# A change to a kernel

A Trainium2 kernel in Tile. Each change is traced through the code before it is run; then its result is given, and at the end why.

## The inputs

From the reference program:

~~~python
D_MODEL = 2048
BATCH = 1
SEQ = 512
DEPTH = 1
D_MIX = D_MODEL
ATT_WIDTH = D_MIX // 2
ATT_HEADS = 16
ATT_HEAD_DIM = ATT_WIDTH // ATT_HEADS
DILATED_PATTERNS = ((128, 1), (512, 4), (2048, 16))
GLA_WIDTH = D_MIX - ATT_WIDTH
GLA_HEADS = 4
GLA_KEY_WIDTH = GLA_WIDTH // 2
GLA_DK = GLA_KEY_WIDTH // GLA_HEADS
GLA_DV = GLA_WIDTH // GLA_HEADS
GLA_GATE_RANK = 16
GLA_GATE_NORM = 16.0
GLA_CHUNK = 64
REL_BUCKETS = 32
REL_MAX_DIST = 1024
EPS = 1e-6
NEG_INF = -1e30
PROJ_SIZES = (ATT_WIDTH, ATT_WIDTH, ATT_WIDTH, ATT_WIDTH,
              GLA_KEY_WIDTH, GLA_KEY_WIDTH, GLA_WIDTH, GLA_WIDTH,
              GLA_GATE_RANK, GLA_GATE_RANK)
PROJ_COLS = int(sum(PROJ_SIZES))
PROJ_SPLITS = [int(s) for s in np.cumsum(PROJ_SIZES)[:-1]]
kernel_name = "hybrid_dilated_attn_gla_block"
_drawn_inputs = setup_inputs
def setup_inputs(seed: int = 0) -> dict:
    key = jax.random.key(seed)
    ks = jax.random.split(key, 14)
    f32 = jnp.float32
    x = jax.random.normal(ks[0], (BATCH, SEQ, D_MODEL), f32)
    c = jax.random.normal(ks[1], (BATCH, D_MODEL), f32)
    w_cond = jax.random.normal(ks[2], (DEPTH, D_MODEL, 3 * D_MODEL), f32) * (0.5 * D_MODEL ** -0.5)
    b_cond = jax.random.normal(ks[3], (DEPTH, 3 * D_MODEL), f32) * 0.02
    w_in = jax.random.normal(ks[4], (DEPTH, D_MODEL, PROJ_COLS), f32) * (D_MODEL ** -0.5)
    gla_gate_up_fwd = jax.random.normal(ks[5], (DEPTH, GLA_GATE_RANK, GLA_KEY_WIDTH), f32) * (GLA_GATE_RANK ** -0.5)
    gla_gate_bias_fwd = jax.random.normal(ks[6], (DEPTH, GLA_KEY_WIDTH), f32) * 0.01
    gla_gate_up_bwd = jax.random.normal(ks[7], (DEPTH, GLA_GATE_RANK, GLA_KEY_WIDTH), f32) * (GLA_GATE_RANK ** -0.5)
    gla_gate_bias_bwd = jax.random.normal(ks[8], (DEPTH, GLA_KEY_WIDTH), f32) * 0.01
    gla_norm_gain = 1.0 + 0.02 * jax.random.normal(ks[9], (DEPTH, GLA_WIDTH), f32)
    rel_bias = jax.random.normal(ks[10], (REL_BUCKETS, ATT_HEADS), f32) * 0.5
    w_out = jax.random.normal(ks[11], (DEPTH, D_MIX, D_MODEL), f32) * (D_MIX ** -0.5)
    final_gain = 1.0 + 0.02 * jax.random.normal(ks[12], (D_MODEL,), f32)
    return {"x": x, "c": c, "w_cond": w_cond, "b_cond": b_cond, "w_in": w_in,
            "gla_gate_up_fwd": gla_gate_up_fwd, "gla_gate_bias_fwd": gla_gate_bias_fwd,
            "gla_gate_up_bwd": gla_gate_up_bwd, "gla_gate_bias_bwd": gla_gate_bias_bwd,
            "gla_norm_gain": gla_norm_gain, "rel_bias": rel_bias, "w_out": w_out,
            "final_gain": final_gain}
def setup_inputs(seed=0):
    import zlib
    import numpy as np
    out = dict(_drawn_inputs(seed))
    spreads = {}
    factors = {'b_cond': 3.817,
     'gla_gate_up_fwd': 3.991,
     'gla_gate_bias_fwd': 49.709,
     'gla_gate_up_bwd': 3.325,
     'gla_gate_bias_bwd': 42.043,
     'gla_norm_gain': 29.018,
     'rel_bias': 5.499,
     'final_gain': 8.358}
    for name, (base, spread) in spreads.items():
        noise = np.random.default_rng([zlib.crc32(name.encode()), seed]).standard_normal(out[name].shape)
        drawn = base * np.exp(spread * noise) if base else spread * noise
        out[name] = __import__('jax').numpy.asarray(drawn.astype(out[name].dtype))
    for name, factor in factors.items():
        out[name] = (out[name] * factor).astype(out[name].dtype)
    return out
~~~

## The kernel

This version passes the check below. Parts that the changes do not touch are left out, as marked.

~~~python
import heapq
from contextlib import ExitStack, nullcontext
import numpy as np
import concourse.bass as bass
import concourse.tile as tile
from concourse import mybir
from concourse._compat import with_exitstack
F32 = mybir.dt.float32
F32R = mybir.dt.float32r
I32 = mybir.dt.int32
AF = mybir.ActivationFunctionType
ALU = mybir.AluOpType
PSUM = bass.MemoryType.PSUM
DRAM = bass.MemoryType.DRAM
P = 128
S = 512
D = 2048
KT = D // P
# ... lines 19 to 23 left out
NREL = 2 * S - 1
# ... lines 25 to 28 left out
def _units():
# ... lines 30 to 36 left out
    return {
        "sa": (r(O_AV, 1024), 1),
        "sb": (r(O_GQ) + qk(0, 1), 1),
        "qk2": (qk(2, 3), 2),
        "qk4": (qk(4, 5), 2),
        "qk6": (qk(6, 7), 2),
        "lr": (r(O_LR, 32), 16),
        "gk": (r(O_GK), 2),
        "gv0": (r(O_GV), 2),
        "gv1": (r(O_GV + 512), 2),
        "ag0": (r(O_AG), 2),
        "ag1": (r(O_AG + 512), 2),
        "gg0": (r(O_GG), 2),
        "gg1": (r(O_GG + 512), 2),
# ... lines 51 to 60 left out
def _runs():
    bucket = _t5_bucket(np.arange(-(S - 1), S))
    seen, at = np.unique(bucket, return_index=True)
    seen = seen[np.argsort(at)]
    runs = []
    for j in range(2):
        cols = np.arange(512 * j, min(512 * j + 512, NREL))
        part = []
        for b, v in enumerate(seen):
            c = cols[bucket[cols] == v] - 512 * j
            if len(c):
                assert len(c) == c[-1] + 1 - c[0]
                if len(c) == 1 and part and part[-1][3]:
                    part[-1][1] = c[0] + 1
                else:
                    part.append([c[0], c[-1] + 1, b, len(c) == 1])
        k = len(part) // 2
        runs.append([[tuple(int(v) for v in r) for r in h] for h in (part[:k], part[k:])])
    return [int(v) for v in seen], runs
BUCKETS, RUNS = _runs()
NREL_B = len(BUCKETS)
E = mybir.EngineType
# ... lines 83 to 96 stand in the diff
    after = {n: [] for n in tasks}
    for n, t in tasks.items():
        for d in t[2]:
            after[d].append(n)
    at = {n: 0.0 for n in tasks}
    events = [(t, i, "", e) for i, (e, t) in enumerate(ready.items())]
    heapq.heapify(events)
    count = len(events)
    busy = dict(ready)
    waiting = {e: [n for n in tasks if tasks[n][0] == e and not left[n]] for e in ready}
    order = []
    while events:
        now, _, kind, x = heapq.heappop(events)
        if kind == "give":
            free[x] += 1
        if kind == "done":
            for n in after[x]:
                left[n] -= 1
                e = tasks[n][0]
                lat = 0.0 if tasks[x][0] == e else 0.9 if tasks[x][0] == "DMA" else 0.2
                at[n] = max(at[n], now + lat)
                if not left[n]:
                    waiting[e].append(n)
                    heapq.heappush(events, (at[n], count, "", e))
                    count += 1
        for e in ready:
            if busy[e] > now + 1e-6:
                continue
            for n in sorted(waiting[e], key=lambda n: -tasks[n][3]):
                _, dur, _, _, _, take, give = tasks[n]
                if at[n] > now + 1e-6 or (take and not free[take]):
# ... lines 128 to 132 left out
                order.append(n)
                new = [(busy[e], "", e), (busy[e], "done", n)]
                if give:
                    new.append((busy[e] + (1.5 if give == "raw" else 0.15), "give", give))
# ... lines 137 to 140 left out
    assert len(order) == len(tasks)
    return order
@with_exitstack
def block_kernel(ctx: ExitStack, tc: tile.TileContext, a: dict):
    nc = tc.nc
    cst = ctx.enter_context(tc.tile_pool(name="cst", bufs=1))
    hp = ctx.enter_context(tc.tile_pool(name="hp", bufs=2))
    wp = ctx.enter_context(tc.tile_pool(name="wp", bufs=3))
    b8 = ctx.enter_context(tc.tile_pool(name="b8", bufs=8))
    mid = ctx.enter_context(ExitStack())
    t2 = mid.enter_context(tc.tile_pool(name="t2", bufs=16))
    gp = mid.enter_context(tc.tile_pool(name="gp", bufs=2))
# ... lines 153 to 156 left out
    dp = ctx.enter_context(tc.tile_pool(name="dp", bufs=1, space=DRAM))
    ctx.enter_context(tc.manual_schedule(engines={E.PE}))
    def T2(name, dt=F32, parts=P):
        return t2.tile([parts, 512], dt, tag="t2", name=name)
    def B8(name, shape, dt=F32):
        return b8.tile([P] + shape, dt, tag="b8", name=name)
    def PJ(name):
        return pp.tile([P, 512], F32, tag="pj", bufs=5, name=name)
    def PA(name):
        return pp.tile([P, 512], F32, tag="pa", bufs=3, name=name)
    mm = nc.tensor.matmul
    tt = nc.vector.tensor_tensor
    stt = nc.vector.scalar_tensor_tensor
# ... lines 170 to 172 left out
    def three(ps, lh, ll, rh, rl, first, last, more=False):
        mm(ps, lh, rh, start=first, stop=False, skip_group_check=more)
        mm(ps, ll, rh, start=False, stop=False, skip_group_check=more)
        mm(ps, lh, rl, start=False, stop=last, skip_group_check=more)
    def const(name, shape, dt=F32):
        t = cst.tile(shape, dt, tag=name, name="c_" + name)
# ... lines 179 to 193 left out
    def RAW(name, shape):
        return wp.tile([P] + shape, F32, tag="raw", bufs=4, name=name)
    start_w = {}
    def start_load(st, k, n=1):
        raw = RAW(f"raw{st}{k}", [1024])
# ... lines 199 to 215 left out
    sel, ch, cl = (T2(n, F32R) for n in ("sel", "c_hi", "c_lo"))
    psw = PA("warm")
    pcs = [PJ(f"pc{j}") for j in range(4)]
    def warm(n):
        for _ in range(n):
            mm(psw, hot[:, :P], hot, start=True, stop=True)
    def spread(j, t, first):
        mm(pcs[j], sel[:, P * j:P * j + P], t, start=first, stop=not first)
    with tc.manual_schedule(engines=PLANNED):
# ... lines 225 to 237 left out
        act(sel[:4], cin[:, 512:], AF.Copy)
        tt(cl[:4], cin[:, :512], ch[:4].bitcast(F32), op=ALU.subtract)
        nc.vector.tensor_scalar(bcond[:, 16:32], bcond[:, 16:32], 1.0, None, op0=ALU.add)
# ... lines 241 to 246 left out
    def cond_sum(dst, w, with_, init):
        nc.vector.tensor_tensor_reduce(out=w, in0=w, in1=with_, op0=ALU.mult, op1=ALU.add,
                                       scale=1.0, scalar=init, accum_out=dst)
    grow = dp.tile([NH, 1024], F32, tag="grow", name="grow")
    rows = []
    def row_load():
        rows.extend(T2(f"bias{j}", parts=NH) for j in range(2))
        rows.append(T2("rel", parts=NH))
        nc.sync.dma_start(rows[2][:, :NREL_B], a["rel"])
        for j in range(2):
            nc.sync.dma_start(rows[j], a["row"][:, 512 * j:512 * j + 512])
    def row_part(j, i):
        t, rel, neg = rows[j], rows[2][:, :NREL_B], rows[2][:, NREL_B:2 * NREL_B]
        if (j, i) == (0, 0):
            act(neg, rel, AF.Copy, scale=-1.0)
        for lo, hi, b, single in RUNS[j][i]:
            if single:
                tt(t[:, lo:hi], t[:, lo:hi], rel[:, b:b + hi - lo], op=ALU.subtract)
            else:
                act(t[:, lo:hi], t[:, lo:hi], AF.Identity, bias=neg[:, b:b + 1])
        if i:
# ... lines 268 to 275 stand in the diff
    def fetch(i):
        if i < len(groups) and i not in raws:
# ... lines 278 to 304 stand in the diff
    def paced(dst, src, **how):
        with tc.issue_after(last["pool"]) if "pool" in last else nullcontext():
            move = nc.gpsimd.dma_start(dst, src, max_dma_last_dim=8192, **how).ins
        tc.add_manual_dep(move, last["hi"].name, mybir.DependencyInfo(
# ... lines 309 to 328 stand in the diff
        return [((q + 0.5) / n, x) for q, x in enumerate(r)]
    def split(i):
        split_hi(i)
        split_lo(i)
    def split_lo(i):
        if i in raws and i not in low:
            u, g = groups[i]
            raw = raws[i].rearrange("p k c -> p (k c)")
            hi, lo = wts[i]
            last["lo"] = tt(lo, raw, hi.bitcast(F32), op=ALU.subtract).ins
            low.add(i)
    def split_hi(i):
        if i < len(groups) and i not in wts:
# ... lines 342 to 347 stand in the diff
                dst = t[:, 0, :], t[:, 1, :]
            wts[i] = dst or (wp.tile([P, 1024], F32R, tag="whi", name=f"{u}{g}h"),
                             wp.tile([P, 1024], F32R, tag="wlo", name=f"{u}{g}l"))
            last["hi"] = act(wts[i][0], raw, AF.Copy).ins
    tasks = {}
    def task(name, eng, dur, deps, prio, fn, take=None, give=None):
        tasks[name] = (eng, dur, deps, prio, fn, take, give)
    x_of = lambda k: xt[k // 4][:, k % 4, :]
    spl, psb, vraw, vv, sqs = {}, {}, {}, {}, {}
    scale = cst.tile([P, KT], F32, tag="scale", name="scale")
    shift = cst.tile([P, KT], F32, tag="shift", name="shift")
    part = cst.tile([P, 3], F32, tag="part", name="part")
    ssum = T2("ssum")
    rstd = gp.tile([P, 512], F32, tag="g", name="rstd")
    rcol = cst.tile([P, 4], F32, tag="rcol", name="rcol")
    def sums(k, e):
        cb = cond_tiles[k, e]
        init = bcond[:, 16 + k:17 + k] if e == 0 else bcond[:, k:k + 1]
        dst = (shift if e else scale)[:, k:k + 1]
        if k == e == 0:
            to = [part[:, z:z + 1] for z in range(3)] + [dst]
            for z in range(4):
                c = slice(512 * z, 512 * z + 512)
# ... lines 371 to 373 left out
    def u_high(k):
        act(h_hi[:, k, :], x_of(k), AF.Copy, scale=scale[:, k:k + 1])
    def u_low(k):
        stt(h_lo[:, k, :], x_of(k), scale[:, k:k + 1], h_hi[:, k, :].bitcast(F32),
            op0=ALU.mult, op1=ALU.subtract)
    def square(k):
        sqs[k] = T2(f"sq{k}") if k else ssum
        act(sqs[k], x_of(k), AF.Square)
    def add_square(k):
        tt(ssum, ssum, sqs.pop(k), op=ALU.add)
    def sum_row():
        psb["row"] = PJ("pss")
        mm(psb["row"], ones, ssum, start=True, stop=True)
    def sum_col():
        psb["col"] = PJ("psc")
        for i in range(4):
            mm(psb["col"][:, i:i + 1], ssum[:, i * P:i * P + P], ones[:, 0:1], start=True, stop=True)
    def inv_rms(dst, src):
        act(dst, src, AF.Ln, bias=epst, scale=1.0 / D)
        act(dst, dst, AF.Exp, scale=-0.5)
    def scaled(k):
        stt(x_of(k), x_of(k), scale[:, k:k + 1], rstd, op0=ALU.mult, op1=ALU.mult)
    def h_high(k):
        act(h_hi[:, k, :], x_of(k), AF.Identity, bias=shift[:, k:k + 1])
    def h_low(k):
        stt(h_lo[:, k, :], x_of(k), shift[:, k:k + 1], h_hi[:, k, :].bitcast(F32),
            op0=ALU.add, op1=ALU.subtract)
    def w_high(st, k, c=slice(0, 1024)):
# ... lines 402 to 404 left out
    def w_low(st, k, c=slice(0, 1024)):
        hi, lo = spl[st, k]
        tt(lo[:, c], start_w[st, k][:, c], hi[:, c].bitcast(F32), op=ALU.subtract)
    def first_products(z, e):
        (wh, wl), hh, hl = spl["a", 0], h_hi[:, 0, :], h_lo[:, 0, :]
# ... lines 410 to 418 left out
        ps, (wh, wl), hh, hl = psb[st, j], spl[st, k], h_hi[:, k, :], h_lo[:, k, :]
# ... lines 420 to 428 left out
    def v_parts(j, g):
        src = vraw[j][:, 256 * g:256 * g + 256].rearrange("p (h e) -> p h e", h=4)
# ... lines 431 to 439 left out
        act(hi, src, AF.Copy, scale=r)
    def v_low(j, g):
        hi, lo, src, r = vps.pop((j, g))
        stt(lo, src, r, hi.bitcast(F32), op0=ALU.mult, op1=ALU.subtract)
    gla = {}
# ... lines 445 to 570 left out
    def attention(pairs):
# ... lines 572 to 578 left out
        def score(h, i):
            def go():
                if h % 8 == 0 and i == 0:
                    cat[h // 8] = B8(f"cat{h // 8}", [4, 512])
                if i == 1 and h != heads[-1]:
                    g_load(h + 1)
                qs, ks, kl, _ = stacks[h]
                q = slice(P * i, P * i + P)
                ps = PA(f"s{h}{i}")
                mm(ps, qs[:, q], ks, start=True, stop=False)
                mm(ps, qs[:, q], kl, start=False, stop=True)
                t = T2(f"p{h}{i}")
                st = sm.tile([P, 3], F32, tag="st", name=f"st{h}{i}", bufs=6)
                nc.vector.tensor_tensor_reduce(
                    out=t, in0=ps, in1=gt[h][:, P * i:P * i + 512], op0=ALU.add, op1=ALU.min,
                    scale=1.0, scalar=3e38, accum_out=st[:, 0:1])
                act(t, t, AF.Exp, bias=st[:, 0:1], scale=-1.0, accum_out=st[:, 1:2])
                nc.vector.reciprocal(st[:, 2:3], st[:, 1:2])
                if (h, i) in ((15, 2), (15, 3)):
                    act(t, t, AF.Copy, scale=st[:, 2:3])
                else:
                    last["pool"] = nc.gpsimd.tensor_scalar(t, t, st[:, 2:3], 1.0, op0=ALU.mult, op1=ALU.mult).ins
                pr_[h, i] = t
            return go
        def turn(h, i):
            def go():
                half, ii = divmod(i, 2)
                if ii == 0:
                    pt[h, half] = B8(f"pt{h}{half}", [2, 4, 256], F32R)
                t = pr_.pop((h, i))
                pk = PA(f"t{h}{i}")
                for kt in range(4):
                    nc.tensor.transpose(pk[:, kt * P:kt * P + P], t[:, kt * P:kt * P + P], ident)
                hi = pt[h, half][:, 0, :, P * ii:P * ii + P]
                lo = pt[h, half][:, 1, :, P * ii:P * ii + P]
                src = pk.rearrange("p (k q) -> p k q", k=4)
                act(hi, src, AF.Copy)
                tt(lo, src, hi.bitcast(F32), op=ALU.subtract)
            return go
        def values(h, half):
            def go():
                t = pt.pop((h, half))
                po = PA(f"o{h}{half}")
                for kt in range(4):
                    for w in range(2):
                        mm(po[:, :256], vv[h // 4][:, kt, h % 4, :], t[:, w, kt, :],
                           start=kt == 0 and w == 0, stop=kt == 3 and w == 1)
                oh = sm.tile([64, 256], F32, tag="oh", name=f"oh{h}{half}", bufs=1)
                act(oh, po[64:128, :256], AF.Copy)
                own = stacks[h][3]
                p = h // 2
                dst = cat[p // 4][own, p % 4, 256 - 256 * half:512 - 256 * half]
                tt(dst[:, ::-1], po[0:64, :256], oh, op=ALU.add)
# ... lines 632 to 646 left out
        at = [start + (q + 0.5) / len(items) * span for q in range(len(items))]
# ... lines 648 to 651 left out
    def gate_half(m, z):
        t = []
        def load():
            if m % 2 and (z or m < 12):
                t.append(two.tile([P, 1024], F32, tag="lh"[1 - z], name=f"rawg{m}{z}"))
# ... lines 657 to 661 left out
        def go():
            raw = t[0]
            with tc.issue_after(last["lo"]), tc.issue_after(masked[-1]) if masked else nullcontext():
                if z == 0:
                    cond_sum(gate0[:, m:m + 1], raw, crow[0], bcond[:, 32 + m:33 + m])
                else:
                    cond_sum(gate[:, m:m + 1], raw, crow[1], gate0[:, m:m + 1])
# ... lines 669 to 673 left out
    def shift_row():
# ... lines 675 to 682 left out
    def bias_half(m, z):
        t = []
        def load():
            t.append(two.tile([P, 1024], F32, tag="h", name=f"rawv{m}{z}") if z else RAW(f"rawv{m}{z}", [1024]))
            nc.sync.dma_start(t[0], a["wv"][m, z])
        def go():
            raw = t[0]
            with tc.issue_after(last["lo"]):
                if z == 0:
                    nc.vector.tensor_tensor_reduce(out=raw, in0=raw, in1=shb[0][:, :1024], op0=ALU.mult, op1=ALU.add,
                                                   scale=1.0, scalar=0.0, accum_out=vbias0[:, m:m + 1])
                else:
                    cond_sum(vbias[:, m:m + 1], raw, shb[0][:, 1024:], vbias0[:, m:m + 1])
# ... lines 696 to 698 left out
    def some_sums(name):
        r = [sum_work.pop(0) for _ in range(SUMS_IN.get(name, len(sum_work)))]
        n = len(r)
        loads = [(max(q - 0.8, 0.05) / n, x[0]) for q, x in enumerate(r)]
        return sorted(loads + [((q + 0.7) / n, x[1]) for q, x in enumerate(r)], key=lambda x: x[0])
    def gla_head(h):
        gq, gk = gla["q"][:, h, :], gla["k"][:, h, :]
        gv = gla[f"v{h // 2}"][:, :, 256 * (h % 2):256 * (h % 2) + 256]
        dirs = [dict(), dict()]
        pos = []
        def gates(d):
            def go():
# ... lines 711 to 722 left out
                rst = gla["rst"]
# ... lines 724 to 746 left out
        def turn(d):
            def go():
                n, x = f"{h}{d}", dirs[d]
                pk = PA("kt" + n)
                for j, c in enumerate(x["order"]):
                    nc.tensor.transpose(pk[:, j * P:j * P + P], x["ki"][:, c * P:c * P + P], ident)
                x["kit"] = T2("kit" + n)
                act(x["kit"][:, :384], pk[:, :384], AF.Copy)
            return go
        def states(d):
            def go():
                n, x = f"{h}{d}", dirs[d]
                sc, prev, x["stq"] = x["sc"], None, []
                pkv = [PA(f"kv{n}{j}") for j in range(2)]
                for j, c in enumerate(x["order"]):
                    o = 256 * (j % 2)
                    mm(pkv[j // 2][:, o:o + 256], x["kit"][:, j * P:j * P + P], gv[:, c, :],
                       start=True, stop=True)
                for j, c in enumerate(x["order"]):
                    o = 256 * (j % 2)
                    kv = pkv[j // 2][:, o:o + 256]
                    st = sm.tile([P, 256], F32, tag="stt", name=f"st{n}{j}", bufs=2)
                    if prev is None:
                        nc.vector.tensor_scalar(st, kv, sc[:, 2, c:c + 1], None, op0=ALU.mult)
                    else:
                        dc = sm.tile([P, 256], F32, tag="stt", name=f"dc{n}{j}", bufs=2)
                        nc.gpsimd.tensor_scalar(dc, prev, sc[:, 1, c:c + 1], 1.0,
                                                op0=ALU.mult, op1=ALU.mult)
                        stt(st, kv, sc[:, 2, c:c + 1], dc, op0=ALU.mult, op1=ALU.add)
                    prev = st
                    nx = c + 1 if d == 0 else c - 1
                    if j % 2 == 0:
                        sq2 = T2(f"sq{n}{j}")
                    act(sq2[:, o:o + 256], st, AF.Copy, scale=sc[:, 0, nx:nx + 1])
                    x["stq"].append((nx, sq2, o))
            return go
        def att():
            patt = []
            for d in range(2):
                pa = PA(f"att{h}{d}")
                for c in range(4):
                    cs = slice(c * P, c * P + P)
                    mm(pa[:, cs], dirs[d]["ki"][:, cs], dirs[d]["qi"][:, cs], start=True, stop=True)
                patt.append(pa)
            at = T2(f"at{h}")
            at3 = at.rearrange("p (n t) -> p n t", n=4)
            act(at, patt[1], AF.Copy)
            nc.vector.copy_predicated(at3, maskf.unsqueeze(1).to_broadcast([P, 4, P]),
                                      patt[0].rearrange("p (n t) -> p n t", n=4))
            masked.append(stt(at3, ident.unsqueeze(1).to_broadcast([P, 4, P]), 1.0, at3,
                              op0=ALU.add, op1=ALU.mult).ins)
            dirs[0]["at"] = at
        def outs(v):
            def go():
                po = PA(f"go{h}{v}")
                for c in range(4):
                    cs = slice(c * P, c * P + P)
                    terms = [(gv[:, c, v * P:v * P + P], dirs[0]["at"][:, cs])]
                    for d in range(2):
                        for nx, sq2, o in dirs[d]["stq"]:
                            if nx == c:
                                terms.append((sq2[:, o + v * P:o + v * P + P], dirs[d]["qi"][:, cs]))
                    for i, (l, r) in enumerate(terms):
                        mm(po[:, cs], l, r, start=i == 0, stop=i == len(terms) - 1)
                sq = T2(f"gsq{h}{v}")
                act(sq, po, AF.Square)
                pos.append((po, sq))
                if v == 1:
                    tt(sq, sq, pos[0][1], op=ALU.add)
            return go
        def norm():
            pn = PA(f"gn{h}")
            sq = pos[1][1]
            hi, lo = T2(f"gsh{h}", F32R), T2(f"gsl{h}", F32R)
            act(hi, sq, AF.Copy)
            tt(lo, sq, hi.bitcast(F32), op=ALU.subtract)
            mm(pn, onesr, hi, start=True, stop=False)
            mm(pn, onesr, lo, start=False, stop=True)
            r = T2(f"gr{h}")
            act(r, pn, AF.Ln, bias=epst, scale=1.0 / 256)
            act(r, r, AF.Exp, scale=-0.5)
            for v in range(2):
                m = 2 * h + v
                if m % 4 == 0:
# ... lines 831 to 839 stand in the diff
        with tc.high_priority(offset=20):
            go()
    spill = []
    def unit(name, natural, side=(), lr=None):
        side = sorted(spill + list(side) + block_sums(name), key=lambda x: x[0])
        spill[:] = [(at - 1, go) for at, go in side if at >= 1]
        side = [x for x in side if x[0] < 1]
        ps = [PJ(f"ps_{name}_{i}") for i in range(4)]
        pos, tick, ticks = 0, 0, 64
        for g in range(KT // 2):
            i0 = gi[name, g]
            split_hi(i0)
            split_hi(i0 + 1)
            for ahead in (2,) if name in SUMS_IN or name == "gg1" else (2, 3):
                fetch(i0 + ahead)
            split_lo(i0)
            hi, lo = wts[i0]
            for i in range(4):
                for kk in range(2):
                    k = 2 * g + kk
                    rh, rl = h_hi[:, k, :], h_lo[:, k, :]
                    if natural:
                        t = slice(i * P, i * P + P)
                        cw = slice(kk * 512, kk * 512 + 512)
                        three(ps[i], rh[:, t], rl[:, t], hi[:, cw], lo[:, cw], k == 0, k == KT - 1)
                    else:
                        c = slice(kk * 512 + i * P, kk * 512 + i * P + P)
                        three(ps[i], hi[:, c], lo[:, c], rh, rl, k == 0, k == KT - 1)
                    tick += 1
                    if tick % 8 == 2:
                        split_lo(i0 + 1)
                    while pos < len(side) and side[pos][0] * ticks <= tick:
                        urgent(side[pos][1])
                        pos += 1
                if lr is not None:
                    lr(4 * g + i)
        while pos < len(side):
            urgent(side[pos][1])
            pos += 1
        return ps
    def gate_evict(ps, catt, name, bias=None):
        for i in range(4):
            sg = T2(f"sg{name}{i}")
            act(sg, ps[i], AF.Silu)
            if bias is None:
                tt(catt[:, i, :], catt[:, i, :], sg, op=ALU.mult)
# ... lines 886 to 891 stand in the diff
    two = mid.enter_context(tc.tile_pool(name="two", bufs=1, reuse_waits="tile"))
    crow = {}
    def cond_half(z):
        crow[z] = two.tile([P, 1024], F32, tag="lh"[z], name=f"crow{z}")
        nc.sync.dma_start(crow[z], bass.AP(cond_row.tensor, cond_row.offset + 1024 * z, [[0, P], [1, 1024]]))
# ... lines 897 to 945 stand in the diff
    ps = unit("gg0", False, gla_head(3) + some_sums("gg0"))
    gate_evict(ps, cat[2], "g0")
    half = [slice(0, 256), slice(256, 512)]
    def part(z, c):
        return cat[z][:, :, half[c]]
    ops = {}
    def operand(name, tiles):
        ops[name] = [t.rearrange("p k (two c) -> p (k two) c", two=2) for t in tiles]
    def halves(name, z, src):
        hi, lo = (t[:, 4 * z:4 * z + 4, :] for t in ops[name])
        def go():
            act(hi, src, AF.Copy)
            tt(lo, src, hi.bitcast(F32), op=ALU.subtract)
        return go
    for n in ("A11", "S3"):
        operand(n, [B8(f"{n}{e}", [4, 512], F32R) for e in "hl"])
    def diff(z):
        d = gp.tile([P, 4, 256], F32, tag="g", name=f"diff{z}")
        tt(d, part(z, 0), part(z, 1), op=ALU.subtract)
        halves("S3", z, d)()
    def to_s1(z):
        tt(part(z, 1), part(2 + z, 1), part(z, 1), op=ALU.subtract)
    def to_s2(z):
        stt(part(z, 0), part(z, 1), -1.0, part(z, 0), op0=ALU.mult, op1=ALU.subtract)
    def to_s4(z):
        tt(part(z, 0), part(2 + z, 0), part(z, 0), op=ALU.add)
    side = [(0.05, halves("A11", 0, part(0, 0))), (0.2, halves("A11", 1, part(1, 0))),
            (0.35, lambda: diff(0)), (0.5, lambda: diff(1)),
            (0.65, lambda: to_s1(0)), (0.8, lambda: to_s2(0))]
    ps = unit("gg1", False, side + some_sums("gg1"))
    gate_evict(ps, cat[3], "g1")
# ... lines 977 to 979 left out
    op = ctx.enter_context(tc.tile_pool(name="op", bufs=1, reuse_waits="tile"))
    for e in "hl":
        t = hp.tile([P, KT, 512], F32R, tag="h", name="c_" + e)
        for z, n in enumerate(("S2", "A22", "S1", "S4")):
            ops.setdefault(n, []).append(
                t[:, 4 * z:4 * z + 4, :].rearrange("p k (two c) -> p (k two) c", two=2))
    gate_b = op.tile([P, 2048], F32, tag="gate", name="gate_b")
    def gate_row():
# ... lines 988 to 990 left out
        act(gt_[:KT, :P], pg[:KT, :P], AF.Copy)
        garow = dp.tile([KT, P], F32, tag="garow", name="garow")
        nc.sync.dma_start(garow, gt_[:KT, :P])
        nc.sync.dma_start(gate_b, bass.AP(garow.tensor, garow.offset, [[0, P], [1, D]]))
    def E_(name):
        return op.tile([P, 512], F32, tag="e", bufs=3, name=name)
# ... lines 997 to 999 left out
    def x_again(pair):
        def go():
            for y in range(2):
                t = B8(f"x{pair}{y}", [4, 512])
                for n in range(2):
                    i = 2 * y + n
                    nc.sync.dma_start(t[:, 2 * n:2 * n + 2, :].rearrange("p k c -> p (k c)"),
                                      a["x"][i * P:i * P + P, 1024 * pair:1024 * pair + 1024])
                    for z in range(2):
                        xo[i, 2 * pair + z] = t[:, 2 * n + z, :]
        return go
    def gain_rows(pair):
        def go():
            for j in (2 * pair, 2 * pair + 1):
                fgain[j] = op.tile([P, 512], F32, tag="fg", bufs=2, name=f"fgain{j}")
                nc.sync.dma_start(fgain[j], bass.AP(a["fgain"].tensor, a["fgain"].offset + 512 * j,
                                                    [[0, P], [1, 512]]))
# ... lines 1017 to 1029 left out
        tt(x_, t, x_, op=ALU.add)
# ... lines 1031 to 1050 left out
    def finish(i, j, s):
        r = inverse(i, j, s)
        rest = [z for z in range(4) if z != j]
        stt(xo[i, j], xo[i, j], r, fgain[j], op0=ALU.mult, op1=ALU.mult)
# ... lines 1055 to 1065 left out
        stt(xo[i, j], xo[i, j], r, fgain[j], op0=ALU.mult, op1=ALU.mult)
# ... lines 1067 to 1074 left out
    def product(pair, prod, ps, first, last, rows=(0, 1)):
        ah, al = ops[with_[prod]]
        for g in range(4):
            s = (pair * len(OUT_ORDER) + OUT_ORDER.index(prod)) * 4 + g
            i0 = gi["O", s]
            ahead = 0 in rows
# ... lines 1081 to 1088 left out
            wh, wl = wts[i0]
# ... lines 1090 to 1113 left out
    for pair, (l, r) in enumerate(OUT_PAIRS):
        end = pair == 1
        g1 = [PA(f"g1{pair}{n}") for n in range(2)]
        product(pair, "P1", g1, True, True)
        p1 = keep(f"p1{pair}", g1)
        gx = [PJ(f"gx{pair}{n}") for n in range(2)]
        product(pair, "P7", gx, True, True)
        p7 = keep(f"p7{pair}", gx)
# ... lines 1122 to 1132 left out
        g2 = [PJ(f"g2{pair}{n}") for n in range(2)]
# ... lines 1134 to 1136 left out
        g3 = [PJ(f"g3{pair}0"), PA(f"g3{pair}1")]
# ... lines 1138 to 1150 left out
def _constants():
    f = np.float32
    rel = np.arange(-(S - 1), S)
    mult = np.zeros(NREL)
# ... lines 1155 to 1159 left out
    rst = np.ones((P, 512), f)
# ... lines 1161 to 1165 left out
def _layout(x, c, w_cond, b_cond, w_in, gla_gate_up_fwd, gla_gate_bias_fwd, gla_gate_up_bwd,
# ... lines 1167 to 1184 left out
    up = np.zeros((4, 2, 16, 2, 512), np.float32)
# ... lines 1186 to 1212 left out
~~~

## The check

Each version is built for the chip and then run in the instruction-level simulator with its race detector on. The run must end, and the outputs must be finite and agree with the reference within bounds. A version can fail by a data race, a semaphore race, a deadlock, NaN or inf, wrong values, a read of memory that it has not written, or a refusal by the build. The simulator fills memory that was never written with NaN and refuses most reads of bytes that still belong to an earlier tile. Tile gives a tile its slot at its first write; tiles of one tag take their slots in the order in which the code first writes them, while other ready work may be reordered; a deadlock over slots is found when the kernel is built.

## Change 1, to the kernel above

~~~diff
--- before.py
+++ after.py
@@ -83,14 +83,15 @@
 PLANNED = {E.Pool, E.DVE, E.Activation, E.SP}
 ATT_AT = (0.17, 0.8, 0.04, 0.05, 0.05)
 GLA_AT = (0.01, 0.02, 0.33, 0.46, 0.46, 0.56, 0.64, 0.76, 0.76, 0.88)
-GLA_FIRST = 0.2
-SUMS_IN = {"qk6": 4, "gk": 4, "gv0": 9, "gv1": 3, "ag0": 7, "ag1": 8, "gg0": 9}
+GLA_FIRST = (0.42, 0.45, 0.6, 0.66, 0.75, 0.79, 0.84, 0.9, 0.92, 0.97)
+SUMS_IN = {"qk4": 5, "qk6": 5, "gk": 6, "ag0": 8, "ag1": 8, "gg0": 9}
 OUT_ORDER = ("P1", "P7", "P6", "P4", "P5", "P3", "P2")
 OUT_PAIRS = ((0, 1), (3, 2))
-OUT_WEIGHTS = {"P1": "11", "P7": "T3", "P6": "T2", "P4": "T4", "P5": "T1", "P3": "22", "P2": "21"}
-OUT_SUMS = {"T1": ("11", "12"), "T3": ("12", "22"), "T2": ("T1", "22"), "T4": ("T2", "21")}
+VAL_ORDER = ("P1", "P7", "P6", "P4", "P2", "P5", "P3")
+WEIGHTS = {"P1": "11", "P7": "T3", "P6": "T2", "P4": "T4", "P5": "T1", "P3": "22", "P2": "21"}
+BLOCK_SUMS = {"T3": ("12", "22"), "T2": ("T3", "11"), "T4": ("T2", "21"), "T1": ("11", "12")}
 OUT_DEEP = 6
-SUM_OPS_IN = {"qk2": 9, "qk4": 9, "qk6": 6, "gk": 6, "gv0": 4, "gv1": 5, "ag0": 7, "ag1": 7, "gg0": 6, "gg1": 5}
+SUM_OPS_IN = {"qk2": 11, "qk4": 11, "qk6": 10, "gk": 9, "V": 6, "ag0": 9, "ag1": 8, "gg0": 8, "gg1": 8}
 def _plan(tasks, free, ready):
     free = dict(free)
     left = {n: len(t[2]) for n, t in tasks.items()}
@@ -268,8 +269,9 @@
             nc.gpsimd.dma_start(grow[:, 512 * j:512 * j + 512], t)
     h_hi = hp.tile([P, KT, 512], F32R, tag="h", name="h_hi")
     h_lo = hp.tile([P, KT, 512], F32R, tag="h", name="h_lo")
-    order = ["qk2", "qk4", "qk6", "gk", "gv0", "gv1", "ag0", "ag1", "gg0", "gg1"]
-    groups = [(u, g) for u in order for g in range(KT // 2)]
+    groups = [(u, g) for u in ("qk2", "qk4", "qk6", "gk") for g in range(KT // 2)]
+    groups += [("V", s) for s in range(4 * len(VAL_ORDER))]
+    groups += [(u, g) for u in ("ag0", "ag1", "gg0", "gg1") for g in range(KT // 2)]
     groups += [("O", s) for s in range(2 * 4 * len(OUT_ORDER))]
     gi = {ug: i for i, ug in enumerate(groups)}
     raws, wts, low, last = {}, {}, set(), {}
@@ -278,27 +280,45 @@
             u, g = groups[i]
             if u == "O":
                 raws[i] = out_fetch(g)
+            elif u == "V":
+                raws[i] = val_fetch(g)
             else:
                 raws[i] = RAW(f"raw_{u}{g}", [2, 512])
                 nc.sync.dma_start(raws[i], a["w_" + u][g])
-    def out_block(pair, which, g):
-        l, r = OUT_PAIRS[pair]
-        j, z = {"11": (l, g), "21": (l, 4 + g), "12": (r, g), "22": (r, 4 + g)}[which]
-        return a[f"w_o{j}"][z]
-    def out_fetch(s):
-        pair, q = divmod(s, 4 * len(OUT_ORDER))
-        what, g = OUT_WEIGHTS[OUT_ORDER[q // 4]], q % 4
-        if s % 2 and s >= OUT_DEEP:
-            t = op.tile([P, 2, 512], F32, tag="raw", bufs=3, name=f"raw_O{s}")
-        else:
-            t = RAW(f"raw_O{s}", [2, 512])
-        if what in OUT_SUMS:
+    def block(pair, which, g):
+        z = 4 * (which[0] == "2") + g
+        if pair == "V":
+            return a["w_gv0" if which[1] == "1" else "w_gv1"][z]
+        return a[f"w_o{OUT_PAIRS[pair][which[1] == '2']}"][z]
+    def block_load(t, pair, what, g):
+        if what in BLOCK_SUMS:
             d = dsum[pair, what, g]
             nc.sync.dma_start(t.rearrange("p k c -> p (k c)"),
                               bass.AP(d.tensor, d.offset, [[1024, P], [1, 1024]]))
         else:
-            nc.sync.dma_start(t, out_block(pair, what, g))
+            nc.sync.dma_start(t, block(pair, what, g))
         return t
+    def out_tile(s, name):
+        if s % 2 and s >= OUT_DEEP:
+            return op.tile([P, 2, 512], F32, tag="raw", bufs=3, name=name)
+        return RAW(name, [2, 512])
+    second = {}
+    def out_fetch(s):
+        pair, q = divmod(s, 4 * len(OUT_ORDER))
+        what, g = WEIGHTS[OUT_ORDER[q // 4]], q % 4
+        t = out_tile(s, f"raw_O{s}")
+        if what == "T1":
+            block_load(t, pair, "11", g)
+            second[gi["O", s]] = block_load(out_tile(s + 1, f"raw_P{s}"), pair, "12", g)
+            return t
+        return block_load(t, pair, what, g)
+    def val_fetch(s):
+        what, g = WEIGHTS[VAL_ORDER[s // 4]], s % 4
+        if s % 3 and (s % 3 == 1 or s < 22):
+            t = two.tile([P, 2, 512], F32, tag=" hl"[s % 3], name=f"raw_V{s}")
+        else:
+            t = RAW(f"raw_V{s}", [2, 512])
+        return block_load(t, "V", what, g)
     dsum = {}
     def flat(t):
         return bass.AP(t.tensor, t.offset, [[2048, 64], [1, 2048]])
@@ -309,20 +329,26 @@
             mybir.DependencyClass.Sync, mybir.DependencyReason.DATA), reason="paced")
     def sum_start(pair, name, g):
         def go():
-            src = OUT_SUMS[name][0]
+            src = BLOCK_SUMS[name][0]
             dsum[pair, name, g] = t = dp.tile([64, 2048], F32, tag=f"{name}{pair}{g}", name=f"{name}{pair}{g}")
-            paced(t, flat(dsum[pair, src, g] if src in OUT_SUMS else out_block(pair, src, g)))
+            paced(t, flat(dsum[pair, src, g] if src in BLOCK_SUMS else block(pair, src, g)))
         return go
     def sum_add(pair, name, g):
         def go():
-            paced(dsum[pair, name, g], flat(out_block(pair, OUT_SUMS[name][1], g)), accum_op=ALU.add)
+            paced(dsum[pair, name, g], flat(block(pair, BLOCK_SUMS[name][1], g)), accum_op=ALU.add)
         return go
-    sum_ops = []
-    for s in range(13):
-        for lag, fn, name in ((0, sum_start, "T1"), (0, sum_start, "T3"), (1, sum_add, "T1"), (1, sum_add, "T3"),
-                              (2, sum_start, "T2"), (3, sum_add, "T2"), (4, sum_start, "T4"), (5, sum_add, "T4")):
-            if 0 <= s - lag < 8:
-                sum_ops.append(fn(*[((s - lag) // 4), name, (s - lag) % 4]))
+    def steps(keys, names):
+        r = []
+        for s in range(len(keys) + 5):
+            for lag, name in enumerate(names):
+                for fn, q in ((sum_start, s - 2 * lag), (sum_add, s - 2 * lag - 1)):
+                    if 0 <= q < len(keys):
+                        r.append(fn(keys[q][0], name, keys[q][1]))
+        return r
+    sum_ops = steps([("V", g) for g in range(4)], ("T3", "T2", "T4"))
+    for q, (fn, g) in enumerate((fn, g) for fn in (sum_start, sum_add) for g in range(4)):
+        sum_ops.insert(3 * q + 1, fn("V", "T1", g))
+    sum_ops += steps([(pair, g) for pair in range(2) for g in range(4)], ("T3", "T2", "T4"))
     def block_sums(name):
         n = SUM_OPS_IN[name]
         r = [sum_ops.pop(0) for _ in range(n)]
@@ -342,6 +368,8 @@
             fetch(i)
             u, g = groups[i]
             raw = raws[i].rearrange("p k c -> p (k c)")
+            if i in second:
+                tt(raw, raw, second[i].rearrange("p k c -> p (k c)"), op=ALU.add)
             dst = None
             if (u, g) == ("O", len(groups) - gi["O", 0] - 4):
                 t = b8.tile([P, 2, 1024], F32R, tag="b8", name="wlast")
@@ -831,9 +859,7 @@
                     cat[2 + m // 4] = B8(f"cat{2 + m // 4}", [4, 512])
                 stt(cat[2 + m // 4][:, m % 4, :], pos[v][0], ggain[:, m:m + 1], r,
                     op0=ALU.mult, op1=ALU.mult)
-        at = GLA_AT
-        if h == 0:
-            at = [GLA_FIRST + (1 - GLA_FIRST) * x for x in at]
+        at = GLA_AT if h else GLA_FIRST
         return list(zip(at, [gates(0), gates(1), turn(0), turn(1), states(0), states(1), att,
                              outs(0), outs(1), norm]))
     def urgent(go):
@@ -886,6 +912,40 @@
             else:
                 stt(catt[:, i, :], catt[:, i, :], bias[:, i:i + 1], sg, op0=ALU.add, op1=ALU.mult)
         lnexp()
+    s_rows = {(n, z): dp.tile([P, 1024], F32, tag=f"{n}{z}", name=f"{n}{z}")
+              for n in ("S3", "S1", "S2", "S4") for z in range(2)}
+    def h_part(h, th, kh, kp):
+        k = 8 * kh + 2 * kp
+        return h[:, k:k + 2, 256 * th:256 * th + 256].bitcast(F32)
+    def pair_tile(name):
+        t = T2(name)
+        return t, t.rearrange("p (k c) -> p k c", k=2)
+    def s_store(n, kp, t):
+        nc.sync.dma_start(s_rows[n, kp // 2][:, 512 * (kp % 2):512 * (kp % 2) + 512], t)
+    def minus_a21(n, th, kh, kp):
+        t, t3 = pair_tile(f"{n}{kp}")
+        e, e3 = pair_tile(f"{n}e{kp}")
+        tt(t3, h_part(h_hi, th, kh, kp), h_part(h_hi, 1, 0, kp), op=ALU.subtract)
+        tt(e3, h_part(h_lo, th, kh, kp), h_part(h_lo, 1, 0, kp), op=ALU.subtract)
+        tt(t, t, e, op=ALU.add)
+        s_store(n, kp, t)
+        return t3
+    def token_sums(kp):
+        def s3():
+            with tc.issue_after(last["lo"]):
+                minus_a21("S3", 0, 0, kp)
+        def rest():
+            with tc.issue_after(last["lo"]):
+                s1 = minus_a21("S1", 1, 1, kp)
+                t2, t23 = pair_tile(f"S2{kp}")
+                stt(t23, s1, -1.0, h_part(h_hi, 0, 0, kp), op0=ALU.mult, op1=ALU.subtract)
+                tt(t23, t23, h_part(h_lo, 0, 0, kp), op=ALU.subtract)
+                s_store("S2", kp, t2)
+                t4, t43 = pair_tile(f"S4{kp}")
+                tt(t43, t23, h_part(h_hi, 0, 1, kp), op=ALU.add)
+                tt(t43, t43, h_part(h_lo, 0, 1, kp), op=ALU.add)
+                s_store("S4", kp, t4)
+        return [(0.3, s3), (0.75, rest)]
     cond_row = dp.tile([1, 2048], F32, tag="cond_row", name="cond_row")
     nc.sync.dma_start(cond_row, sb[0:1, :])
     first.close()
@@ -897,49 +957,133 @@
     for p in range(2):
         qk_evict(p, psb["b", 4 + 2 * p], psb["b", 5 + 2 * p])
     for n, p in (("qk2", 0), ("qk4", 2), ("qk6", 4)):
-        ps = unit(n, False, attention((p, p + 1)) + ([(0.05, shift_row)] + some_sums(n) if p == 4 else []))
+        ps = unit(n, False, attention((p, p + 1)) + token_sums(p // 2)
+                  + ([(0.05, shift_row)] if p == 2 else []) + (some_sums(n) if p else []))
         for q in range(2):
             qk_evict(p + 2 + q, ps[2 * q], ps[2 * q + 1])
-    ps = unit("gk", False, attention((6, 7)) + [(0.5, lambda: cond_half(0))] + some_sums("gk"))
+    ps = unit("gk", False, attention((6, 7)) + token_sums(3) + some_sums("gk"))
     gla["k"] = B8("gkt", [4, 512])
     for i in range(4):
         act(gla["k"][:, i, :], ps[i], AF.Copy)
-    lrb = B8("lrb", [KT, 32])
-    nc.sync.dma_start(lrb, a["w_lr"][0])
-    lrs = B8("lrs", [KT, 2, 32], F32R)
-    act(lrs[:, :, 0, :], lrb, AF.Copy)
-    tt(lrs[:, :, 1, :], lrb, lrs[:, :, 0, :].bitcast(F32), op=ALU.subtract)
+    lrb = T2("lrb")
+    nc.sync.dma_start(lrb.rearrange("p (k c) -> p k c", k=KT), a["w_lr"][0])
+    lrs = gp.tile([P, KT, 2, 32], F32R, tag="g", name="lrs")
+    lrb3 = lrb.rearrange("p (k c) -> p k c", k=KT)
+    act(lrs[:, :, 0, :], lrb3, AF.Copy)
+    tt(lrs[:, :, 1, :], lrb3, lrs[:, :, 0, :].bitcast(F32), op=ALU.subtract)
     plr = PA("plr")
-    at_tick = {8 + 3 * k // 2: k for k in range(KT)}
-    def lr_tick(n):
-        if n in at_tick:
-            k = at_tick[n]
-            w = lrs[:, k, :, :].rearrange("p a b -> p (a b)")
-            mm(plr[:64], w, h_hi[:, k, :], start=k == 0, stop=False)
-            mm(plr[:64], w, h_lo[:, k, :], start=False, stop=k == KT - 1)
-    ps = unit("gv0", True, some_sums("gv0"), lr=lr_tick)
+    def low_rank(k):
+        w = lrs[:, k, :, :].rearrange("p a b -> p (a b)")
+        mm(plr[:64], w, h_hi[:, k, :], start=k == 0, stop=False)
+        mm(plr[:64], w, h_lo[:, k, :], start=False, stop=k == KT - 1)
+    lrt = T2("lrt", parts=32)
+    upr = []
+    def up_load():
+        upr.append(RAW("upr", [2, 512]))
+        nc.sync.dma_start(upr[0], a["up"])
+        gla["rst"] = T2("rst")
+        nc.scalar.dma_start(gla["rst"], a["rst"])
+    def up_split():
+        gla["up"] = gp.tile([P, 2, 512], F32R, tag="g", name="ups")
+        act(gla["up"], upr[0], AF.Copy)
+        tt(gla["up"][64:128], upr[0][64:128], gla["up"][64:128].bitcast(F32), op=ALU.subtract)
+    def lr_stack():
+        lrr = gp.tile([P, 512], F32R, tag="g", name="lrst")
+        act(lrt, plr[32:64], AF.Copy)
+        tt(lrt, plr[0:32], lrt, op=ALU.add)
+        for g in range(2):
+            act(lrr[64 * g:64 * g + 32], lrt, AF.Copy)
+            tt(lrr[64 * g + 32:64 * g + 64], lrt, lrr[0:32].bitcast(F32), op=ALU.subtract)
+        gla["lr"] = lrr
     gla["v0"] = B8("gv0", [4, 512])
-    for i in range(4):
-        act(gla["v0"][:, i, :], ps[i], AF.Copy)
-    lrt = T2("lrt", parts=32)
-    lrr = gp.tile([P, 512], F32R, tag="g", name="lrst")
-    act(lrt, plr[32:64], AF.Copy)
-    tt(lrt, plr[0:32], lrt, op=ALU.add)
-    for g in range(2):
-        act(lrr[64 * g:64 * g + 32], lrt, AF.Copy)
-        tt(lrr[64 * g + 32:64 * g + 64], lrt, lrr[0:32].bitcast(F32), op=ALU.subtract)
-    gla["lr"] = lrr
-    upr = RAW("upr", [2, 512])
-    nc.sync.dma_start(upr, a["up"])
-    gla["up"] = gp.tile([P, 2, 512], F32R, tag="g", name="ups")
-    act(gla["up"], upr, AF.Copy)
-    tt(gla["up"][64:128], upr[64:128], gla["up"][64:128].bitcast(F32), op=ALU.subtract)
-    gla["rst"] = T2("rst")
-    nc.scalar.dma_start(gla["rst"], a["rst"])
-    ps = unit("gv1", True, gla_head(0) + some_sums("gv1"))
-    gla["v1"] = B8("gv1", [4, 512])
-    for i in range(4):
-        act(gla["v1"][:, i, :], ps[i], AF.Copy)
+    def h_view(th, kh):
+        return lambda k, t: [h[:, 8 * kh + k, 256 * th + t.start:256 * th + t.stop] for h in (h_hi, h_lo)]
+    s_raw, s_split = {}, {}
+    def s_load(n, z):
+        def go():
+            s_raw[n, z] = RAW(f"raw{n}{z}", [1024])
+            nc.sync.dma_start(s_raw[n, z], s_rows[n, z])
+        return go
+    def s_parts(n, z):
+        def go():
+            t = s_split[n, z] = B8(f"v{n}{z}", [2, 1024], F32R)
+            act(t[:, 0, :], s_raw[n, z], AF.Copy)
+            tt(t[:, 1, :], s_raw[n, z], t[:, 0, :].bitcast(F32), op=ALU.subtract)
+        return go
+    def s_view(n):
+        def at(k, t):
+            c = slice(256 * (k % 4) + t.start, 256 * (k % 4) + t.stop)
+            return [s_split[n, k // 4][:, e, c] for e in range(2)]
+        return at
+    tokens = {"P1": h_view(0, 0), "P4": h_view(1, 1), "P2": h_view(0, 1),
+              "P7": s_view("S3"), "P6": s_view("S2"), "P5": s_view("S1"), "P3": s_view("S4")}
+    def values_unit(side):
+        n_groups = 4 * len(VAL_ORDER)
+        for p, n in enumerate(VAL_ORDER):
+            if n in ("P7", "P6", "P5", "P3"):
+                name = {"P7": "S3", "P6": "S2", "P5": "S1", "P3": "S4"}[n]
+                for z in range(2):
+                    q = 4 * p + 2 * z
+                    side.append((max(q - 5, 0.1) / n_groups, s_load(name, z)))
+                    side.append(((q - 1.9) / n_groups, s_parts(name, z)))
+        side = sorted(side + block_sums("V"), key=lambda x: x[0])
+        spill[:] = [(at - 1, go) for at, go in side if at >= 1]
+        side = [x for x in side if x[0] < 1]
+        pos, tick, ticks = 0, 0, 4 * n_groups
+        v0, chains, p7 = gla["v0"], {}, []
+        first_of = {"P1": "g1", "P7": "gx", "P2": "g2", "P3": "g3"}
+        chain_of = {"P1": "g1", "P6": "g1", "P5": "g1", "P7": "gx", "P4": "gx", "P2": "g2", "P3": "g3"}
+        for p, n in enumerate(VAL_ORDER):
+            c_ = chain_of[n]
+            if n in first_of:
+                chains[c_] = [PJ(f"ps_gv_{n}{r}") for r in range(2)]
+            ps = chains[c_]
+            for g in range(4):
+                i0 = gi["V", 4 * p + g]
+                split_hi(i0)
+                split_hi(i0 + 1)
+                for ahead in (2, 3, 4, 5):
+                    fetch(i0 + ahead)
+                split_lo(i0)
+                wh, wl = wts[i0]
+                for r in range(2):
+                    for kk in range(2):
+                        k = 2 * g + kk
+                        ah, al = tokens[n](k, slice(P * r, P * r + P))
+                        cw = slice(512 * kk, 512 * kk + 512)
+                        three(ps[r], ah, al, wh[:, cw], wl[:, cw], n in first_of and k == 0, k == 7,
+                              n not in first_of)
+                        tick += 1
+                        if tick >= 10 and tick % 2 == 0 and tick < 42:
+                            low_rank((tick - 10) // 2)
+                        while pos < len(side) and side[pos][0] * ticks <= tick:
+                            urgent(side[pos][1])
+                            pos += 1
+                    if r == 0:
+                        split_lo(i0 + 1)
+            for r in range(2):
+                if n == "P1":
+                    act(v0[:, r, :], ps[r], AF.Copy)
+                elif n == "P7":
+                    p7.append(T2(f"p7{r}"))
+                    act(p7[r], ps[r], AF.Copy)
+                elif n == "P6":
+                    act(v0[:, 2 + r, :], ps[r], AF.Copy)
+                elif n == "P4":
+                    tt(v0[:, 2 + r, :], ps[r], v0[:, 2 + r, :], op=ALU.add)
+                elif n == "P2":
+                    tt(v0[:, r, :], ps[r], v0[:, r, :], op=ALU.add)
+                elif n == "P5":
+                    if r == 0:
+                        gla["v1"] = B8("gv1", [4, 512])
+                    act(gla["v1"][:, r, :], ps[r], AF.Copy)
+                    stt(gla["v1"][:, 2 + r, :], ps[r], -1.0, p7[r], op0=ALU.mult, op1=ALU.subtract)
+                else:
+                    tt(gla["v1"][:, r, :], ps[r], gla["v1"][:, r, :], op=ALU.subtract)
+        while pos < len(side):
+            urgent(side[pos][1])
+            pos += 1
+    values_unit([(0.1, up_load), (0.3, up_split), (0.385, lr_stack), (0.93, lambda: cond_half(0))] + gla_head(0))
     for j in range(2):
         ps = unit(f"ag{j}", False, gla_head(1 + j) + some_sums(f"ag{j}"))
         gate_evict(ps, cat[j], f"a{j}", vbias[:, 4 * j:4 * j + 4])
~~~

### Trace

1. Hunks in order.
 - Constants: `GLA_FIRST` becomes ten times. `SUMS_IN` and `SUM_OPS_IN` are redistributed. `VAL_ORDER` and `BLOCK_SUMS` are new.
 - `groups`: the 16 gv0/gv1 groups become 28 "V" groups.
 - Fetch code: `val_fetch` uses tag "raw" (4 slots) and `two` tags "h"/"l" (1 slot each). For T1, `out_fetch` loads two blocks, the second of them recorded in `second`. `steps` builds the DRAM sums.
 - `split_hi`: adds `second[i]` into raw.
 - `gla_head`: takes head 0's times from `GLA_FIRST`.
 - `s_rows` (DRAM) and `token_sums`: use t2 tiles and SP stores.
 - Units: `shift_row` moves to qk4, `lrb` to t2, `lrs` to gp. `values_unit` uses pj, b8, raw, t2 and `plr` in pa.

2. Sum counts. The V steps give 4*3*2 = 24, the T1 inserts 8 and the output steps 8*3*2 = 48, so 80 in all. `SUM_OPS_IN` is 11+11+10+9+6+9+8+8+8 = 80. The first three units pop 32, exactly all V sums, so `dsum["V",...]` exists before V4, the first summed block, is fetched in group 0. For one key, T3 starts at s=q and adds at q+1, T2 copies T3 at q+2, and T4 copies T2 at q+4. Each source is finished in program order first. This closes.

3. Is the algebra right? Printed: S1=A22-A21, S3=A11-A21, S2=-S1-A11, S4=S2+A12; T1=B11+B12, T3=B12+B22, T2=T3+B11, T4=T2+B21.
 - P1+P6+P7+P4 = A21B11+A22B21, stored in `v0[:, 2 + r, :]`.
 - P1+P6+P5 = A21B22-A22B22-A11(B12+B22). Negated and minus P7 it gives A22B22+A21B12, the lower half of v1.
 - P3 minus it gives A11B12+A12B22, the upper half.
 - P1+P2 gives A11B11+A12B21.
 All four blocks are correct. `p7` is copied before P4 extends chain gx.

4. Token layout. `s_store` puts pair kp at column 512*(kp%2) of row tile kp//2. `s_view` reads `256 * (k % 4)` from tile k//4. For k=5: kp=2, tile 1, kk=1, column 256; both sides agree. Pairs 0,1,2 are written in qk2, qk4 and qk6, and pair 3 in gk. `s_load` comes in V, and the stores and loads use the same DRAM tiles, so Tile orders them. Closed.

5. PSUM. P1 takes two pj slots and P7 two. P4's `tt` ends gx before P2 asks for two, and P5's reads end g1 before P3. Five slots suffice. P6 after P1 writes with start=False into the same bank. The Trainium skill (PSUM) says the bits stay set until the next `first_mm` on that bank and quadrant, and a matmul without it accumulates. Between P1 and P6 each chain's bank belongs to that chain alone, and ScalarE/VectorE reads change no bits. `low_rank` runs at even ticks 10..40, k=0..15. `plr` is a separate bank, and `lr_stack` at 0.385*112 = 43.1 fires on tick 44. Closed.

6. The b8 slots in V. Counting cat0, cat1, q, k and v0 as held gives five (the lines that make q are left out). S3's two halves make seven and S2_0 makes eight. S2_1 is written at tick 33, after groups 4 and 5 have used S3_0. Later S1_0, S1_1 and S4_0 fill the three free slots. gv1 takes S1_0's slot (groups 20 and 21 done), S4_1 takes S1_1's, and cat2 at 0.97*112 = 108.6 takes S4_0's (groups 24 and 25 done). No cycle appears.

7. The raw slots. First-write order is V0, V3, S3_0, S3_1, V6, up, S2_0, V9, S2_1, V12, and so on.
 - V6 needs V0, split in gk's last group. up needs V3, split by group 2. S2_0 needs S3_0, split at tick 9. V9 needs S3_1, split at tick 17, and is not used until group 8.
 - At the end: S4_0, V24, S4_1, V26, V27, ag0. V26 waits for V23 (group 22), V27 for S4_0 (22.1), and ag0 for V24 (group 23).
 Each release precedes the need.

8. Tags h/l. V1 takes "h" at gk tick 56. The last bias load in gk comes no later than tick 45, and its use comes at tick 61, so V1 waits and then follows. The last "l" is s=20, since s=23 and s=26 use raw. `cond_half(0)` on "l" at 0.93*112 = 104.2 follows it. The first gate sums need `crow[0]` in ag0, because 5+5+6 = 16 uses up the bias halves in gk. Closed.

9. gp: lrs, ups, then lrst. lrst takes the lrs slot after `low_rank(15)` at tick 40, and is written at tick 44. `lrs` is 16*2*32 = 1024 words, equal to `ups`. t2: `p7` holds two slots until group 23 ends, beside rst and head 0's tiles. Printed or named long-lived tiles come to about fourteen of sixteen. The gate temporaries are left out, but they fall at 0.42 to 0.45, when few are live.

10. Output T1: `raw_O{s}` and `raw_P{s}` come from opposite tags, since `out_tile(s + 1)` flips parity. Each group then holds one slot of each and frees both in its split. `second[gi["O", s]]` matches the key i that `split_hi` tests. The add precedes `act` and reads two fetched SBUF tiles. Closed.

11. Engine legality. `token_sums` reads h through F32 bitcasts, all on partitions 0..127, so the VectorE quadrant rule is met. `stt(..., ps[r], -1.0, p7[r])` has one PSUM input. The sum DMAs that accumulate stay on gpsimd, which the Trainium skill (DMA) requires. `issue_after(last["lo"])` names a DVE instruction already made by an earlier `split_lo`.

12. Is anything lost between gk and V? `unit` merges `spill + list(side)`, while `values_unit` sorts `side + block_sums("V")` and then overwrites `spill[:]`. An attention item placed at 1 or later in gk would never be issued, leaving part of cat[1] unwritten. With `ATT_AT`, the last of 40 items would stand at 0.17 + 0.8*39.5/40 = 0.96. One lag of 0.05 added gives 1.01, outside gk. The lines that apply the lags are left out, so the printed lines prove no lost item. This stays open.

13. Weighing. Algebra, counts, layouts and slot orders all close. The riskiest new access is the weight and token traffic through the four raw slots, closed by `split_lo(i0 + 1)` and `s_parts` preceding each later need. The open point is the dropped `spill`; were it non-empty, cat[1] would be read unwritten. With nothing printed to prove that, the forecast is a pass with real doubt.

Verdict before the run: it passes the check (chance of passing: 60 in 100).

### Result

The version read memory that it had not written, or went out of bounds.

~~~text
RuntimeError: Attempt to read data for sbuf tensor cat1_2987 (id: 415) accessed memory that's potentially conflicting with
  - vv1_1097 (line 163, id: 154)
~~~

## Trying a fix

Step 12 found it: `values_unit` never merges `spill`, then overwrites it. The read of `cat1_2987` meets bytes still owned by `vv1_1097`, both likely in `b8` (line 163); the unissued item is likely the last `values` of head 15, which writes part of `cat[1]`.

~~~diff
--- before.py
+++ after.py
@@ -1027,5 +1027,5 @@
                     side.append((max(q - 5, 0.1) / n_groups, s_load(name, z)))
                     side.append(((q - 1.9) / n_groups, s_parts(name, z)))
-        side = sorted(side + block_sums("V"), key=lambda x: x[0])
+        side = sorted(spill + side + block_sums("V"), key=lambda x: x[0])
         spill[:] = [(at - 1, go) for at, go in side if at >= 1]
         side = [x for x in side if x[0] < 1]
~~~

Items left over from gk enter V before the overwrite. One at 1.01 in gk stands at 0.01, tick 2 of 112. That precedes `plr` at tick 10, S3_0's parts at tick 9 and `v0` at tick 16, so the late transposes and values have PSUM and `b8` slots, and `cat[1]` is completed. The risks are a slot order through left-out attention lines and a second fault that the early stop hid in the V slots or output sums. Chance of passing: 77 in 100.

The patched version passed the check.

The run confirms that the read conflict is gone with `spill` merged, and no other fault shows; the patched version was not run on a chip. It does not show which item was lost: the head 15 item and its 1.01 rest on left-out lines. The use of `b8` does not: line 163 of the changed file is the `return` of `B8`, and `cat[1]` is made by `B8`. The patch cures the fault, adds no wait of its own and gives up no part of the change. The printed code shows no other place to mend.

## Why change 1 failed

The deciding rule is the check's: most reads of bytes that still belong to an earlier tile are refused, here the read of `cat[1]`. Before the change the call after gk was `unit("gv0", ...)`, whose `sorted(spill + list(side) + block_sums(name), ...)` issued the carried-over items.

A chip would be harmed (not run): by the code, the spilled attention values are never computed, so old bytes enter the output.

The trace in hindsight. Step 12 reached the place and even named cat[1], but it left the point open because "the printed lines prove no lost item". Step 13 then forecast a pass.

It allowed that gk's spill might be empty, though its own sum gave 1.01 as soon as 0.05 is added to the last item. Elimination over printed code would have added weight to that point, though not proof: in the earlier kernel head 0's times ended at 0.2 + 0.8*0.88 = 0.904, the gg1 list at 0.8, and both sum lists stayed below 1. Only attention could feed `spill`, so the list exists for late attention work, and gk is the attention unit just before `values_unit`.

Step 6's b8 count left out any late `pt` tiles used by spilled items, so it rested on the same assumption. The patched version issues the spilled items in V and passes, so the slots suffice with them too.

To carry over. When a loop that drains a carried-over work list is replaced by a new function, check that the new function takes in the old list before overwriting it, and ask which producers can fill it.
